# A change to a kernel

A Trainium2 kernel in Tile. Each change is traced through the code before it is run; then its result is given, and at the end why.

## The inputs

From the reference program:

~~~python
D_MODEL = 2048
BATCH = 1
SEQ = 256
DEPTH = 1
FOX_HEAD_DIM = 128
FOX_WIDTH = D_MODEL // 2
FOX_HEADS = FOX_WIDTH // FOX_HEAD_DIM
RWKV_HEAD_DIM = 64
RWKV_WIDTH = D_MODEL // 2
RWKV_HEADS = RWKV_WIDTH // RWKV_HEAD_DIM
DECAY_LORA = max(32, int(round(D_MODEL ** 0.5 * 1.8 / 32)) * 32)
AAA_LORA = max(32, int(round(D_MODEL ** 0.5 * 1.8 / 32)) * 32)
Q_BLOCK = 128
RMS_EPS = 1e-6
GN_EPS = 64e-5
L2_EPS = 1e-12
FOX_SIZES = (FOX_WIDTH, FOX_WIDTH, FOX_WIDTH, FOX_WIDTH, FOX_HEADS)
RWKV_SIZES = (RWKV_WIDTH, RWKV_WIDTH, RWKV_WIDTH, RWKV_WIDTH, DECAY_LORA, AAA_LORA)
FOX_COLS = sum(FOX_SIZES)
RWKV_COLS = sum(RWKV_SIZES)
IN_COLS = FOX_COLS + RWKV_COLS + 2 * D_MODEL
MLA_NOPE = 128
MLA_ROPE = 64
MLA_V = 128
MLA_HEADS = D_MODEL // MLA_V
MLA_Q_RANK = 768
MLA_KV_RANK = 512
MLA_QK = MLA_NOPE + MLA_ROPE
ROPE_THETA = 10000.0
SWA_HEAD_DIM = 64
SWA_HEADS = D_MODEL // SWA_HEAD_DIM
SWA_KV_HEADS = 4
SWA_GROUP = SWA_HEADS // SWA_KV_HEADS
WINDOW = 128
def setup_inputs(seed=0):
    out = dict(first_inputs(seed))
    for name, value in second_inputs(seed + 1).items():
        if name != "x":
            out[name + "_2"] = value
    return out
def setup_inputs(seed=0):
    import zlib
    import numpy as np
    out = dict(_drawn_inputs(seed))
    spreads = {}
    factors = {'rwkv_w2': 8.0,
     'rwkv_a0': 5.82,
     'rwkv_k_k': 5.3,
     'rwkv_k_a': 3.909,
     'rwkv_r_k': 4.783,
     'rwkv_ln_w': 4.603,
     'rwkv_ln_b': 8.0,
     'g_q_lat_2': 6.059,
     'g_kv_lat_2': 2.793,
     'sinks_2': 20.349,
     'conv_b_2': 7.499,
     'rel_bias_2': 5.973}
    for name, (base, spread) in spreads.items():
        noise = np.random.default_rng([zlib.crc32(name.encode()), seed]).standard_normal(out[name].shape)
        drawn = base * np.exp(spread * noise) if base else spread * noise
        out[name] = __import__('jax').numpy.asarray(drawn.astype(out[name].dtype))
    for name, factor in factors.items():
        out[name] = (out[name] * factor).astype(out[name].dtype)
    return out
~~~

## The kernel

This version passes the check below. Parts that the changes do not touch are left out, as marked.

~~~python
import math
from collections import deque
from contextlib import ExitStack
import numpy as np
import concourse.bass as bass
import concourse.tile as tile
from concourse import mybir
F32 = mybir.dt.float32
F32R = mybir.dt.float32r
AF = mybir.ActivationFunctionType
ALU = mybir.AluOpType
AX = mybir.AxisListType
PSUM = bass.MemoryType.PSUM
DRAM = bass.MemoryType.DRAM
D = 2048
S = 256
KT = 16
# ... lines 18 to 39 left out
        o += c
    return d, o
CO, NC0 = _offs(CST)
# ... lines 43 to 48 stand in the diff
POOL_LO = (1, 2)
HOLDX, HOLD2, HOLD3, NORM_SPLIT = True, (9, 15), (9, 15), 2
NORM_MIX = "ADBADBADBADBADBA"
# ... lines 52 to 54 left out
def program(tc, I, O, dbg=None):
# ... lines 56 to 58 left out
    def dump(name, ap):
        if dbg is not None and name in dbg:
            sp.dma_start(dbg[name], ap)
    cpool = es.enter_context(tc.tile_pool(name="cpool", bufs=1))
    stream = es.enter_context(tc.tile_pool(name="stream", bufs=3))
    hpool = es.enter_context(tc.tile_pool(name="hpool", bufs=1))
# ... lines 65 to 68 left out
        return psm.tile([128, 512], F32, tag="mm", name=name)
    def sbank(name="sb"):
        return pss.tile([128, 512], F32, tag="sd", name=name)
    def mm(out, lhsT, rhs, start=True, stop=True):
        pe.matmul(out, lhsT=lhsT, rhs=rhs, start=start, stop=stop)
# ... lines 74 to 77 left out
    st = {"rate": 3}
# ... lines 79 to 99 left out
    def chunk(src, n, fns, posts):
        c = {"src": src, "n": n, "parts": len(fns), "raw": None}
        chunks.append(c)
        for p, (f, q) in enumerate(zip(fns, posts)):
            units.append({"c": c, "p": p, "f": f, "post": q})
# ... lines 105 to 135 stand in the diff
    def block_a(srcs, xf, nw, kn, kc, evac, last=False, norm=False):
        d = {}
# ... lines 138 to 152 stand in the diff
        nlast = int(last)
        for i, src in enumerate(srcs[: nch - nlast]):
            fns = []
            for p in range(2):
                def f(hi, lo, k0=i * kn + p * h):
                    if k0 == 0:
                        d["ps"] = [bank(), bank()]
                    for t in range(2):
                        part(t, k0, hi, lo)
                fns.append(f)
            chunk(src, kn * nw, fns, [None, both if i == nch - 1 else None])
        if nlast:
            cs = []
            for src in srcs[nch - nlast :]:
                c = {"src": src, "n": kn * nw, "parts": 2, "raw": None}
# ... lines 168 to 171 left out
            def f():
                for t in range(2):
                    for i, c in enumerate(cs):
                        for p in range(2):
                            hi, lo = c[p]
                            part(t, (nch - nlast + i) * kn + p * h, hi, lo)
                    evac(t, d["ps"][t])
# ... lines 179 to 187 left out
    ident, blk, one, caus = CC("ident"), CC("blk"), CC("one"), CC("caus")
    mod = cpool.tile([128, 96], F32, name="mod")
    modp = cpool.tile([128, 192], F32, name="modp")
    silc = cpool.tile([128, D], F32, name="silc")
# ... lines 192 to 196 left out
    def split(src, hi, lo):
        act.copy(hi, src)
        dve.tensor_tensor(out=lo, in0=src, in1=hi.bitcast(F32), op=ALU.subtract)
    def rsqrt_small(out, ss, n, scale, eps, p):
        t = p.tile([128, 8], F32, tag="rs_t", name="rs_t", bufs=2)
# ... lines 202 to 213 stand in the diff
            for t in range(2):
                pe.transpose(ps[:, t * 128 : (t + 1) * 128], xn[:, t, k * 128 : (k + 1) * 128], ident)
            kind = NORM_MIX[k]
            x = work.tile([128, S], F32, tag="bh", name="bh", bufs=4)
            if kind == "B":
                last["act"] = act.activation(x, ps[:, :S], AF.Identity, bias=bcol(k), scale=gcol(k))
            else:
                last["dve"] = dve.tensor_scalar(x, ps[:, :S], gcol(k), bcol(k), op0=ALU.mult, op1=ALU.add)
            last["act"] = act.copy(hi[:, k, :], x)
            (dve if kind == "A" else pool).tensor_tensor(out=lo[:, k, :], in0=x, in1=hi[:, k, :].bitcast(F32), op=ALU.subtract)
            if k in marks:
                hold.append((last["act"].ins, last["dve"].ins))
        return last["act"]
    hold = []
    PAR = (slice(0, 64), slice(64, 128))
    x_ap = I["x"].rearrange("(t p) d -> p t d", p=128)
# ... lines 230 to 232 left out
    def start():
        with tc.tile_pool(name="p0", bufs=1) as p0:
            xs = p0.tile([128, 2, D], F32, name="xs")
# ... lines 236 to 245 left out
            sp.dma_start(cst[:, :NCA], I["cst"][:, :NCA])
            st["prefetch"]()
            sp.dma_start(vec, I["vec"])
            sp.dma_start(cst[:, NCA:], I["cst"][:, NCA:])
            for h in range(4):
                x0, x1 = (xs[:, t, h * 512 : (h + 1) * 512] for t in range(2))
                jk = p0.tile([128, 2, 512], F32, tag="jk0", name="jk0", bufs=2)
                act.activation(jk[:, 0, :], x0, AF.Square, accum_out=ss[:, 0, h : h + 1])
                dve.tensor_tensor_reduce(out=jk[:, 1, :], in0=x1, in1=x1, op0=ALU.mult, op1=ALU.add, scale=1.0,
                                         scalar=0.0, accum_out=ss[:, 1, h : h + 1])
# ... lines 256 to 262 stand in the diff
                dve.tensor_scalar(x0, x0, rstd[:, 0:1], None, op0=ALU.mult)
                act.activation(x1, x1, AF.Identity, scale=rstd[:, 1:2])
                for k in range(4 * h, 4 * h + 4):
# ... lines 266 to 269 left out
                    ia = act.activation(hi[:, k, :], ps[:, :S], AF.Identity, scale=g)
                    iv = dve.scalar_tensor_tensor(lo[:, k, :], ps[:, :S], g, hi[:, k, :].bitcast(F32), op0=ALU.mult, op1=ALU.subtract)
                    marks.append((ia.ins, iv.ins))
            hold.extend(marks[k] for k in HOLD0)
# ... lines 274 to 280 stand in the diff
    gb_d = dr.tile([KT, 128, S], F32, name="gb_d")
    def open1():
# ... lines 283 to 287 left out
        pw = B["pw"] = B["w1"].enter_context(tc.tile_pool(name="pw", bufs=1))
        B["c1"] = pw.tile([128, NC1], F32, name="cst1")
        sp.dma_start(B["c1"], I["cst1"])
# ... lines 291 to 303 left out
    def shift_evac(ps, out, i, np_=128):
        act.activation(out, ps[:np_, :S], AF.Identity, scale=omu[:np_, i : i + 1])
        dve.scalar_tensor_tensor(out[:, 1:S], ps[:np_, 0 : S - 1], V("mu", i)[:np_], out[:, 1:S],
                                 op0=ALU.mult, op1=ALU.add)
    def ev_lw(ps):
# ... lines 309 to 322 left out
        def cumsum_cols():
# ... lines 324 to 326 left out
            act.copy(B["cq"].rearrange("p a b -> p (a b)"), psc[:, :16])
            dump("cq", B["cq"])
        defer(cumsum_cols)
        dump("tw", tw)
    def ev_la(ps):
        shift_evac(ps, B["ad"], 33, 96)
        dump("ad", B["ad"])
        bcast_row(silc, I["rows"][0:1, :], D)
        for h in range(8):
            c = slice(h * 256, (h + 1) * 256)
            cth = B["pw"].tile([128, 256], F32, tag="g_sp", name="cth", bufs=2)
            act.activation(cth, silc[:, c], AF.Tanh, scale=0.5)
            dve.tensor_scalar(cth, cth, 0.5, 0.5, op0=ALU.mult, op1=ALU.add)
            dve.tensor_tensor(out=silc[:, c], in0=cth, in1=silc[:, c], op=ALU.mult)
    tile_b(I["wrk"][32], hT, ev_lw)
    tile_b(I["wrk"][33], hT, ev_la)
    def rwkv_group(g, r, kr, vr, zb):
# ... lines 344 to 348 left out
        sp.dma_start(wl, I["lora"][g])
        pl = sbank("pl")
        mm(pl[:, 0:S], wl[:, 0, :], tw)
        mm(pl[:, S:512], wl[:, 1, :], ad)
        yield
        LC = s2("q0", [128, 2, S], "LC")
        EK = s2("q1", [128, 2, S], "EK")
# ... lines 356 to 360 left out
        E, kk = EK[:, 0, :], EK[:, 1, :]
# ... lines 362 to 377 left out
        act.activation(cs, cs, AF.Exp, scale=-1.0)
# ... lines 379 to 386 left out
        act.activation(rn, rn, AF.Exp, scale=-0.5)
# ... lines 388 to 430 left out
        BK = s2("q1", [128, 2, S], "BK")
# ... lines 432 to 439 left out
        for L, src in ((pL, Bh), (pL2, Kh)):
# ... lines 441 to 501 left out
        py = sbank("pY")
# ... lines 503 to 547 left out
        th = EK_th = BK[:, 0, :]
        act.activation(th, zb, AF.Tanh, scale=0.5)
        yield
        dve.tensor_tensor(out=c3(Y), in0=c3(Y), in1=sm[:, 2, :].unsqueeze(2).to_broadcast([128, 4, 64]), op=ALU.mult)
        dve.scalar_tensor_tensor(th, th, 1.0, zb, op0=ALU.add, op1=ALU.mult)
# ... lines 553 to 562 left out
    def mk_group(g):
        grp = {}
        for qi, nm in enumerate("rkvz"):
            def ev(ps, nm=nm, i=qi * 8 + g):
                grp[nm] = B["pw"].tile([128, S], F32, tag="in_" + nm, name="in_" + nm, bufs={"r": 3, "k": 3, "v": 4, "z": 4}[nm])
                shift_evac(ps, grp[nm], i)
                if nm == "z":
                    side.append(rwkv_group(g, grp["r"], grp["k"], grp["v"], grp["z"]))
            tile_b(I["wrk"][qi * 8 + g], hT, ev)
    tb_d = dr.tile([128, 32, 383], F32, name="tb_d")
    def bias_rows(i):
        if i == 0:
# ... lines 575 to 586 left out
            act.copy(tbs, pb[:, :383])
# ... lines 588 to 592 left out
    def softmax_steps(tt, nh, scores, addt, extra_min, extra_den, wk, pv):
# ... lines 594 to 604 left out
        for i in range(nh):
            for qb in range(2):
                n, o = 128 * (qb + 1), 128 * qb
                dve.tensor_tensor_reduce(out=tt[:, i, o : o + n], in0=pss_[i][:, o : o + n], in1=addt(i, qb), op0=ALU.add,
                                         op1=ALU.min, scale=1.0, scalar=3e38,
                                         accum_out=mn[:, 2 * i + qb : 2 * i + qb + 1])
        if extra_min is not None:
            extra_min(mn[:, :nst])
        for i in range(nh):
            for qb in range(2):
                n, o, c = 128 * (qb + 1), 128 * qb, 2 * i + qb
                act.activation(tt[:, i, o : o + n], tt[:, i, o : o + n], AF.Exp, bias=mn[:, c : c + 1],
                               scale=-1.0, accum_out=den[:, c : c + 1])
        yield
        if extra_den is not None:
# ... lines 620 to 632 left out
        for i in range(nh):
            act.copy(tt[:, i, :], pts[i][:, :384])
# ... lines 635 to 655 left out
    for nb in range(2):
        def ev(t, p, nb=nb):
            act.copy(B["vt"][:, t, nb * 512 : (nb + 1) * 512], p)
        block_a([I["wfv"][nb * 4 + c] for c in range(4)], hT, 512, 4, KT, ev)
    def mk_fox(h):
        d = {}
# ... lines 662 to 677 stand in the diff
        def ev(ps, n=n):
            th = B["pw"].tile([128, S], F32, tag="g_sp", name="g_sp", bufs=2)
            act.activation(th, ps[:, :S], AF.Tanh, scale=0.5)
            sp.dma_start(gb_d[n], th)
        tile_b(I["wg1"][KT + n], hT, ev)
    def open_proj():
        drain()
        dump("oa", B["oaf"])
        dump("ob", B["obf"])
# ... lines 687 to 700 stand in the diff
        for i in range(2):
            if n2 == 0:
                for j in range(4 * i, 4 * i + 4):
                    action(lambda j=j: split_o("oa", j))
            def ev(ps, n=2 * n2 + i):
                act.activation(B["t1"][:, n, :], ps[:, :S], AF.Tanh, scale=0.5)
            tile_b(I["wg1"][2 * n2 + i], hT, ev)
        def ev(ps, n):
            dve.scalar_tensor_tensor(B["t1"][:, n, :], B["t1"][:, n, :], 1.0, ps[:, :S], op0=ALU.add, op1=ALU.mult)
# ... lines 710 to 716 stand in the diff
            dve.tensor_tensor(out=gb, in0=gb, in1=t1[:, n, :], op=ALU.add)
            act.activation(m[0][:, n, :], gb, AF.Identity, scale=0.5)
            dve.scalar_tensor_tensor(m[1][:, n, :], gb, 0.5, m[0][:, n, :].bitcast(F32), op0=ALU.mult, op1=ALU.subtract)
        tiles_b(I["wpr"][n2], lambda: B["ob"], 8, 1, [lambda ps, n=2 * n2 + i, f=ev: f(ps, n) for i in range(2)])
    xb_d = dr.tile([2, 128, D], F32, name="xb_d")
    x1_d = dr.tile([2, 128, D], F32, name="x1_d")
    G_d = dr.tile([2, D], F32, name="G_d")
    gs1 = cpool.tile([128, 16], F32, name="gs1")
    gs2 = cpool.tile([128, 16], F32, name="gs2")
    def load_out(nb):
        c = slice(nb * 512, (nb + 1) * 512)
# ... lines 728 to 734 stand in the diff
        pm = B["pm"] = B["w2"].enter_context(tc.tile_pool(name="pm2", bufs=1))
        B["hg"] = pm.tile([128, 2, D], F32, name="hg")
        B["ss"] = pm.tile([128, 2, 2, 4], F32, name="ss")
        B["s"] = pm.tile([128, 2, 8], F32, name="s_n2")
        B["xr"] = pm.tile([128, 2, D], F32, name="xr")
        B["gf"] = pm.tile([128, D], F32, name="gf")
# ... lines 741 to 744 left out
    for nb in range(4):
        def ev(t, p, nb=nb):
            pm, hg, ss = B["pm"], B["hg"], B["ss"]
            c = slice(nb * 512, (nb + 1) * 512)
            xr = B["xr"][:, t, c]
            if t == 0 and nb < 3:
                load_out(nb + 1)
            dve.tensor_tensor(out=hg[:, t, c], in0=p, in1=xr, op=ALU.add)
            jk = pm.tile([128, 512], F32, tag="jk", name="jk", bufs=2)
            act.activation(jk, hg[:, t, c], AF.Square, accum_out=ss[:, t, 0, nb : nb + 1])
            iv = dve.tensor_tensor(out=xr, in0=hg[:, t, c], in1=B["gf"][:, c], op=ALU.mult)
            jk = pm.tile([128, 512], F32, tag="jk", name="jk", bufs=2)
            ia = act.activation(jk, xr, AF.Square, accum_out=ss[:, t, 1, nb : nb + 1])
            if nb < 3:
                return
            if t == 1 and HOLDX:
                hold.append((ia.ins, iv.ins))
            s = B["s"]
            sums, v, r = s[:, t, 0:2], s[:, t, 2:4], s[:, t, 4:6]
            if t == 1:
                scale_rows(0)
            dve.tensor_reduce(out=sums, in_=ss[:, t], axis=AX.X, op=ALU.add)
            dve.scalar_tensor_tensor(v[:, 1:2], sums[:, 0:1], 1e-6, sums[:, 1:2], op0=ALU.mult, op1=ALU.add)
            dve.tensor_scalar(v[:, 1:2], v[:, 1:2], 1.0 / D, 1e-12, op0=ALU.mult, op1=ALU.add)
            pool.tensor_tensor(out=r[:, 1:2], in0=v[:, 1:2], in1=mhalf[:, 0:1], op=ALU.pow)
            rsqrt_small(r[:, 0:1], sums[:, 0:1], 1, 1.0 / D, 1e-6, pm)
            if t == 1:
                scale_rows(1)
        def scale_rows(t):
            for b in range(4):
# ... lines 775 to 778 left out
                else:
                    act.activation(o, x, AF.Identity, scale=r)
        block_a([I["wout"][nb * 4 + kc] for kc in range(4)], lambda: B["m"], 512, 4, KT, ev, nb == 3, nb == 3)
    def second_norm():
        pm, hg = B["pm"], B["hg"]
        end = norm_T(hg, lambda k: gs1[:, k : k + 1], lambda k: mod[:, k : k + 1], pm, HOLD2)
        for t in range(2):
            with tc.issue_after(end.ins):
# ... lines 787 to 793 stand in the diff
    def open2():
        B["b3"] = ExitStack()
        pa = B["b3"].enter_context(tc.tile_pool(name="pa", bufs=1))
        B["o2a"] = pa.tile([128, KT, S], F32, name="o2a")
        B["o2b"] = pa.tile([128, KT, S], F32, name="o2b")
        B["b4"] = ExitStack()
        pl = B["pl"] = B["b4"].enter_context(tc.tile_pool(name="pl", bufs=1))
        nsk = B["nsk"] = pl.tile([128, 32], F32, name="nsk")
        bcast_row(nsk, I["sinks"][0:1, :], 32)
        dve.tensor_scalar(nsk, nsk, -1.0, None, op0=ALU.mult)
        B["ks"] = pl.tile([128, 2, S], F32, name="ks")
# ... lines 805 to 819 stand in the diff
        def swa_pair(qt, kt, hs, half):
            h0 = hs[0]
            pl, ks, vs, nsk, o2b = B["pl"], B["ks"], B["vs"], B["nsk"], B["o2b"]
            Mt = []
            for h in hs:
                M = pl.tile([128, 256], F32, tag="s_M", name="s_M", bufs=6)
# ... lines 826 to 828 left out
            tt = pl.tile([128, 2, 384], F32, tag="a_t", name="a_t", bufs=3)
            R = PAR[half]
            res = {}
            def scores(i, qb, out):
                mm(out, qt[i][R, qb * 128 : (qb + 1) * 128], ks[R, kt, : 128 * (qb + 1)])
# ... lines 834 to 836 left out
            def extra_den(mn, den):
                e = pl.tile([128, 4], F32, tag="s_e", name="s_e", bufs=3)
                ev = e.rearrange("p (a b) -> p a b", b=2)
                v = mn.rearrange("p (a b) -> p a b", b=2)
                pool.tensor_tensor(out=ev, in0=v, in1=nsk[:, h0 : h0 + 2].unsqueeze(2).to_broadcast([128, 2, 2]), op=ALU.subtract)
# ... lines 842 to 851 left out
            yield from softmax_steps(tt, 2, scores, lambda i, qb: Mt[i][:, 256 - 128 * (qb + 1) : 256], extra_min, extra_den, pl, pv)
            act.copy(o2b[:, h0 // 2, :], res["po"][:, :S])
            yield
        for gp in range(2):
            for q in range(4):
                d = {}
                for i in range(2):
                    def ev(ps, d=d, i=i, gp=gp, q=q):
                        t = d[i] = B["pl"].tile([128, S], F32, tag="s_q", name="s_q", bufs=6)
                        act.activation(t, ps[:, :S], AF.Identity, scale=-0.125)
                        if i:
                            ha = gp * 16 + q * 2
                            side.append(swa_pair(d, gp, (ha, ha + 1), 0))
                            side.append(swa_pair(d, gp, (ha + 8, ha + 9), 1))
                    tile_b(I["wsw"][gp * 8 + q * 2 + i], hT, ev)
        def C2(n):
            o, c = C2O[n]
            return B["c2"][:, o : o + c]
        def rope(ps, out, scale):
            pl = B["pl"]
            raw = pl.tile([128, S], F32, tag="rp_raw", name="rp_raw", bufs=2)
            act.activation(raw, ps, AF.Identity, scale=scale)
            pool.tensor_tensor(out=out, in0=raw, in1=C2("cos"), op=ALU.mult)
            def turn():
                pr = sbank("rot")
                mm(pr[:, :S], C2("rot"), raw)
                t1 = pl.tile([128, S], F32, tag="rp_t", name="rp_t", bufs=2)
                dve.tensor_tensor(out=t1, in0=pr[:, :S], in1=C2("sin"), op=ALU.mult)
                dve.tensor_tensor(out=out, in0=out, in1=t1, op=ALU.add)
            defer(turn)
        for base, n, gname, dim in ((6, 4, "g_kv", 512), (0, 6, "g_q", 768)):
            d = {}
            for i in range(n):
                def ev(ps, i=i, d=d, base=base, n=n, gname=gname, dim=dim):
                    pl = B["pl"]
# ... lines 887 to 893 stand in the diff
                        mm(pst[:, :S], one, sq, i == 0, i == n - 1)
                        if i == n - 1:
                            ms = pl.tile([128, S], F32, tag="rp_raw", name="l_ms", bufs=2)
                            rb = pl.tile([128, S], F32, tag="rp_t", name="l_rb", bufs=2)
                            tq = pl.tile([128, S], F32, tag="rp_raw", name="l_tq", bufs=2)
                            dve.tensor_scalar(ms, pst[:, :S], 1.0 / dim, 1e-6, op0=ALU.mult, op1=ALU.add)
                            act.activation(rb, ms, AF.Ln)
                            act.activation(rb, rb, AF.Exp, scale=-0.5)
                            dve.tensor_tensor(out=tq, in0=rb, in1=rb, op=ALU.mult)
                            dve.tensor_tensor(out=tq, in0=tq, in1=ms, op=ALU.mult)
                            dve.tensor_scalar(tq, tq, -0.5, 1.5, op0=ALU.mult, op1=ALU.add)
# ... lines 905 to 916 stand in the diff
            tt = pl.tile([128, 2, 384], F32, tag="a_t", name="a_t", bufs=3)
            res = {}
            def scores(i, qb, out):
                n = 128 * (qb + 1)
                R = PAR[i]
                mm(out, qn[i][:, qb * 128 : (qb + 1) * 128], kn[i][:, :n], True, False)
                mm(out, qr[R, qb * 128 : (qb + 1) * 128], krr[R, :n], False, True)
# ... lines 924 to 929 left out
            yield from softmax_steps(tt, 2, scores, lambda i, qb: caus[:, 256 - 128 * (qb + 1) : 256], None, None, pl, pv)
            act.copy(o2a[:, 2 * hp : 2 * hp + 2, :].rearrange("p a b -> p (a b)"), res["po"])
            yield
        for q4 in range(4):
            d = {"v": [None, None], "k": {}, "r": {}, "q": {}}
            def ev_uv(t, p, d=d):
                for pr in range(2):
# ... lines 937 to 945 stand in the diff
            def ev_q(ps, i, d=d, q4=q4):
                d["q"][i] = B["pl"].tile([128, S], F32, tag="m_q", name="m_q", bufs=5)
                act.activation(d["q"][i], ps[:, :S], AF.Identity, scale=MS)
                if i % 2:
                    pr = i // 2
# ... lines 951 to 957 stand in the diff
        for b, o in ((1, "o2b"), (0, "o2a")):
            def close_attn():
                drain()
                dump("o2a", B["o2a"])
                dump("o2b", B["o2b"])
# ... lines 963 to 969 stand in the diff
                action(close_attn)
            for n in range(KT):
                def ev(ps, n=n, b=b, o=o):
                    th = B["pl"].tile([128, S], F32, tag="rp_raw", name="g2_th", bufs=2)
                    act.activation(th, ps[:, :S], AF.Tanh, scale=0.5)
# ... lines 975 to 981 stand in the diff
                tile_b(I["wg2"][b * KT + n], hT, ev)
        def gate_rows(i, moff, gname, dst, work):
# ... lines 984 to 988 left out
            gt = work.tile([16, 128], F32, tag="gr_t", name="gr_t")
            act.copy(gt, pt[:16, :128])
# ... lines 991 to 997 stand in the diff
            px = B["px"] = B["b3"].enter_context(tc.tile_pool(name="px", bufs=1))
            B["G1"] = px.tile([128, D], F32, name="G1")
            gate_rows(0, 32, "g_post_mix", B["G1"], px)
            B["xb"] = px.tile([128, 2, D], F32, name="xb")
            B["mg"] = px.tile([128, 2, D], F32, name="mg")
            B["xn"] = px.tile([128, 2, D], F32, name="xn")
# ... lines 1004 to 1008 left out
        for nb in range(4):
            def ev(t, p, nb=nb):
# ... lines 1011 to 1021 left out
                rsqrt_small(s[:, t, 1:2], s[:, t, 0:1], 1, 1.0 / D, 1e-6, px)
                if t == 0:
                    return
                for t in range(2):
                    for b in range(4):
                        c = slice(b * 512, (b + 1) * 512)
                        y, x = mg[:, t, c], xb[:, t, c]
                        if t == 0 and b >= X1_DVE:
                            act.activation(y, y, AF.Identity, scale=s[:, t, 1:2])
# ... lines 1031 to 1035 left out
                for t in range(2):
                    dve.tensor_reduce(out=s[:, t, 2:3], in_=ss[:, t, 1], axis=AX.X, op=ALU.add)
                    rsqrt_small(s[:, t, 3:4], s[:, t, 2:3], 1, 1.0 / D, 1e-6, px)
                for b in range(4):
                    c = slice(b * 512, (b + 1) * 512)
                    for t in range(2):
                        if (t + 2 * b) % 8 in XN_ACT:
                            act.activation(B["xn"][:, t, c], mg[:, t, c], AF.Identity, scale=s[:, t, 3:4])
                        else:
                            dve.tensor_scalar(B["xn"][:, t, c], mg[:, t, c], s[:, t, 3:4], None, op0=ALU.mult)
            block_a([I["wo"][nb * 4 + kc] for kc in range(4)], lambda: B["mx"], 512, 4, KT, ev, nb == 3, nb == 3)
        def third_norm():
            px, mg = B["px"], B["mg"]
            norm_T(B["xn"], lambda k: gs2[:, k : k + 1], lambda k: mod[:, 48 + k : 49 + k], px, HOLD3)
# ... lines 1050 to 1056 stand in the diff
        NF = 44
        out_ap = O["out"].rearrange("(t p) d -> p t d", p=128)
# ... lines 1059 to 1065 stand in the diff
        for i in range(NF):
            us = {}
            for b in range(2):
                def ev(ps, i=i, b=b, us=us):
                    pu = B["pu"]
                    j = i + b * NF
                    u = us[b] = pu.tile([128, S], F32, tag=f"u{b}", name="u", bufs=2)
                    act.activation(u, ps[:, :S], AF.Identity, bias=V("cb", j), scale=V("cw2", j))
                    dve.scalar_tensor_tensor(u[:, 1:S], ps[:, 0 : S - 1], V("cw1", j), u[:, 1:S], op0=ALU.mult, op1=ALU.add)
                    dve.scalar_tensor_tensor(u[:, 2:S], ps[:, 0 : S - 2], V("cw0", j), u[:, 2:S], op0=ALU.mult, op1=ALU.add)
                    if b:
                        th = pu.tile([128, S], F32, tag="uth", name="uth", bufs=2)
# ... lines 1078 to 1094 stand in the diff
        for nb in range(4):
            def ev(t, p, nb=nb):
                py, yg, x1, ss = B["py"], B["yg"], B["x1"], B["ss"]
                if t == 0 and 0 < nb < 3:
                    sp.dma_start(x1[:, nb - 1, :], x1_d[nb - 1])
                c = slice(nb * 512, (nb + 1) * 512)
                jk = py.tile([128, 512], F32, tag="jk3", name="jk3", bufs=1)
                act.activation(jk, p, AF.Square, accum_out=ss[:, t, nb : nb + 1])
                dve.tensor_tensor(out=yg[:, t, c], in0=p, in1=B["G2"][:, c], op=ALU.mult)
                if nb < 3:
                    return
                s = B["s"][:, t, :]
                dve.tensor_reduce(out=s[:, 0:1], in_=ss[:, t], axis=AX.X, op=ALU.add)
                rsqrt_small(s[:, 1:2], s[:, 0:1], 1, 1.0 / D, 1e-6, py)
                for b in range(4):
                    c = slice(b * 512, (b + 1) * 512)
                    if b == 0:
                        act.activation(yg[:, t, c], yg[:, t, c], AF.Identity, scale=s[:, 1:2])
                        pool.tensor_tensor(out=yg[:, t, c], in0=yg[:, t, c], in1=x1[:, t, c], op=ALU.add)
                    else:
                        dve.scalar_tensor_tensor(yg[:, t, c], yg[:, t, c], s[:, 1:2], x1[:, t, c], op0=ALU.mult, op1=ALU.add)
                    sp.dma_start(out_ap[:, t, c], yg[:, t, c])
            block_a([I["wdn"][nb * 11 + kc] for kc in range(11)], lambda: B["g"], 512, 4, NF, ev, 2 * (nb == 3))
# ... lines 1118 to 1124 left out
    for i, c in enumerate(chunks):
        if c.get("norm"):
            quiet |= set(range(i - NORM_QUIET[0], i + NORM_QUIET[1]))
    n2, n3 = (i for i, c in enumerate(chunks) if c.get("norm"))
    cnt = {}
    m0 = 0
    for lo, hi, m1 in ((ADA_FIRST, n2 - 1, ADA_CUT[0]), (n2 + 1, n3 - 18, ADA_CUT[1]), (n3 + 2, n3 + 82, 96)):
        slots = [i for i in range(lo, hi) if i not in quiet]
# ... lines 1133 to 1136 left out
    for i, c in enumerate(chunks):
# ... lines 1138 to 1142 left out
    hpos = {(id(e), p): i for i, (e, p) in enumerate(halves)}
    nd = {"dma": 0, "sp": 0}
    def ahead(cur, splits=SPLIT_AHEAD):
        c, p = cur
        at = hpos[(id(c), p)]
        lim = min(len(halves), at + RAW_AHEAD + 1)
        while nd["dma"] < lim:
            e, q = halves[nd["dma"]]
            raw = stream.tile([128, 1024], F32, tag="raw", name="raw", bufs=RAW_BUFS)
            if "ada" in e:
                sp.dma_start(raw, I["wada"][e["ada"]][:, q * 1024 : q * 1024 + 1024])
            else:
                n = e["n"] // 2
                raw = raw[:, :n]
                sp.dma_start(raw, e["src"][:, q * n : q * n + n])
            e[q] = raw
# ... lines 1159 to 1163 left out
        while nd["sp"] <= lim:
            e, q = halves[nd["sp"]]
            raw = e[q]
            if "ada" in e:
                i = 2 * e["ada"] + q
                dve.tensor_tensor_reduce(out=raw, in0=raw, in1=silc[:, q * 1024 : q * 1024 + 1024], op0=ALU.mult, op1=ALU.add,
                                         scale=1.0, scalar=0.0, accum_out=modp[:, i : i + 1])
            else:
                n = e["n"] // 2
                hi = stream.tile([128, 1024], F32R, tag="whi", name="whi", bufs=W_BUFS)[:, :n]
                lo = stream.tile([128, 1024], F32R, tag="wlo", name="wlo", bufs=W_BUFS)[:, :n]
# ... lines 1175 to 1182 left out
    for u in units:
# ... lines 1184 to 1189 left out
        else:
            hi, lo = u["c"][u["p"]]
# ... lines 1192 to 1265 left out
def layout(inp):
    A = {k: np.asarray(v) for k, v in inp.items()}
# ... lines 1268 to 1282 left out
    pf = _tb(A["w_proj_fox"][0], ar(D))
    pr = _tb(A["w_proj_rwkv"][0], ar(D))
# ... lines 1285 to 1294 left out
    for gp in range(2):
# ... lines 1296 to 1305 left out
    for q4 in range(4):
# ... lines 1307 to 1341 left out
def kernel(**inputs):
# ... lines 1343 to 1346 left out
    I = {k: nc.dram_tensor("in_" + k, a.shape, mybir.dt.from_np(a.dtype), kind="ExternalInput").ap() for k, a in arrays.items()}
# ... lines 1348 to 1352 left out
~~~

## The check

Each version is built for the chip and then run in the instruction-level simulator with its race detector on. The run must end, and the outputs must be finite and agree with the reference within bounds. A version can fail by a data race, a semaphore race, a deadlock, NaN or inf, wrong values, a read of memory that it has not written, or a refusal by the build. The simulator fills memory that was never written with NaN and refuses most reads of bytes that still belong to an earlier tile. Tile gives a tile its slot at its first write; tiles of one tag take their slots in the order in which the code first writes them, while other ready work may be reordered; a deadlock over slots is found when the kernel is built.

## Change 1, to the kernel above

~~~diff
--- before.py
+++ after.py
@@ -43,6 +43,7 @@
 C1O, NC1 = _offs(CST1)
 C2O, NC2 = _offs(CST2)
 RAW_BUFS, RAW_AHEAD, SPLIT_AHEAD, W_BUFS = 4, 4, 2, 4
+TOT_BUFS = 4
 ADA_FIRST, ADA_CUT = 8, (50, 84)
 HOLD0 = (4, 11, 15)
 NWARM = 20
@@ -105,31 +106,34 @@
     def action(fn):
         units.append({"c": None, "f": fn, "post": None})
     def mats(ps, hi, lo, x, k0, kn, first, last, off=0):
-        xh, xl = x
         for k in range(kn):
             c = slice(off + k * 128, off + (k + 1) * 128)
-            mm(ps, hi[:, c], xh[:, k0 + k, :], first and k == 0, False)
-            mm(ps, hi[:, c], xl[:, k0 + k, :], False, False)
-            mm(ps, lo[:, c], xh[:, k0 + k, :], False, last and k == kn - 1)
-    def tile_b(src, xf, evac):
+            mm(ps, hi[:, c], x[:, k0 + k].rearrange("p a s -> p (a s)"), first and k == 0, False)
+            mm(ps[:, :S], lo[:, c], x[:, k0 + k, 0, :], False, last and k == kn - 1)
+    def total(ps, into=None):
+        u = stream.tile([128, S], F32, tag="tot", name="tot", bufs=TOT_BUFS) if into is None else into
+        dve.tensor_tensor(out=u, in0=ps[:, :S], in1=ps[:, S:], op=ALU.add)
+        return u
+    def tile_b(src, xf, evac, into=None):
         d = {}
         def f0(hi, lo):
             d["ps"] = bank()
-            mats(d["ps"][:, :S], hi, lo, xf(), 0, 8, True, False)
+            mats(d["ps"], hi, lo, xf(), 0, 8, True, False)
         def f1(hi, lo):
-            mats(d["ps"][:, :S], hi, lo, xf(), 8, 8, False, True)
-        chunk(src, 2048, [f0, f1], [None, lambda: evac(d["ps"])])
-    def tiles_b(src, xf, kn, per, evacs):
+            mats(d["ps"], hi, lo, xf(), 8, 8, False, True)
+        chunk(src, 2048, [f0, f1], [None, lambda: evac(total(d["ps"], into() if into else None))])
+    def tiles_b(src, xf, kn, per, evacs, into=None):
         fns, posts = [], []
         for p in range(2):
             d = {}
             def f(hi, lo, d=d):
                 for i in range(per):
                     d[i] = bank()
-                    mats(d[i][:, :S], hi, lo, xf(), 0, kn, True, True, off=i * kn * 128)
+                    mats(d[i], hi, lo, xf(), 0, kn, True, True, off=i * kn * 128)
             def q(d=d, p=p):
                 for i in range(per):
-                    evacs[p * per + i](d[i])
+                    j = p * per + i
+                    evacs[j](total(d[i], into(j) if into else None))
             fns.append(f)
             posts.append(q)
         chunk(src, 2 * per * kn * 128, fns, posts)
@@ -138,15 +142,15 @@
         h = kn // 2
         nch = len(srcs)
         def part(t, k0, hi, lo):
-            xh, xl = xf()
+            x = xf()
             ts_ = slice(t * 128, (t + 1) * 128)
             o = d["ps"][t][:, :nw]
             for k in range(h):
                 c = slice(k * nw, (k + 1) * nw)
                 kk = k0 + k
-                mm(o, xh[:, kk, ts_], hi[:, c], kk == 0, False)
-                mm(o, xh[:, kk, ts_], lo[:, c], False, False)
-                mm(o, xl[:, kk, ts_], hi[:, c], False, kk == kc - 1)
+                mm(o, x[:, kk, 0, ts_], hi[:, c], kk == 0, False)
+                mm(o, x[:, kk, 0, ts_], lo[:, c], False, False)
+                mm(o, x[:, kk, 1, ts_], hi[:, c], False, kk == kc - 1)
         def both():
             for t in range(2):
                 evac(t, d["ps"][t])
@@ -202,12 +206,14 @@
         dve.tensor_scalar(t[:, :n], ss, scale, eps, op0=ALU.mult, op1=ALU.add)
         pool.tensor_tensor(out=out, in0=t[:, :n], in1=mhalf[:, :n], op=ALU.pow)
     def new_hT():
-        st["hT"] = (hpool.tile([128, KT, S], F32R, tag="hhi", name="hhi"), hpool.tile([128, KT, S], F32R, tag="hlo", name="hlo"))
+        st["hT"] = hpool.tile([128, KT, 2, S], F32R, tag="hx", name="hx")
     def hT():
         return st["hT"]
+    def hilo(x):
+        return x[:, :, 0, :], x[:, :, 1, :]
     def norm_T(xn, gcol, bcol, work, marks):
         new_hT()
-        hi, lo = hT()
+        hi, lo = hT()[:, :, 0, :], hT()[:, :, 1, :]
         last = {}
         for k in range(KT):
             ps = sbank("nt")
@@ -256,7 +262,7 @@
             dve.tensor_reduce(out=s2, in_=ss, axis=AX.X, op=ALU.add)
             rsqrt_small(rstd, s2, 2, 1.0 / D, 1e-6, p0)
             new_hT()
-            hi, lo = hT()
+            hi, lo = hilo(hT())
             marks = []
             for h in range(4):
                 x0, x1 = (xs[:, t, h * 512 : (h + 1) * 512] for t in range(2))
@@ -274,7 +280,7 @@
             dve.tensor_scalar(omu, V("mu", 0, 34), -1.0, 1.0, op0=ALU.mult, op1=ALU.add)
             dve.tensor_scalar(w0h, V("w0", 0, 8), 0.5, None, op0=ALU.mult)
             dve.tensor_scalar(a0h, V("a0", 0, 8), 0.5, None, op0=ALU.mult)
-        dump("h1T", hT()[0].bitcast(F32))
+        dump("h1T", hT()[:, :, 0, :].bitcast(F32))
     action(start)
     B = {}
     cT_d = dr.tile([8, S], F32, name="cT_d")
@@ -662,16 +668,16 @@
         def ev_q(ps):
             d["q"] = B["pw"].tile([128, S], F32, tag="f_q", name="f_q", bufs=2)
             act.activation(d["q"], ps[:, :S], AF.Identity, scale=-(128 ** -0.5))
-        def ev_k(ps):
+        def in_k():
             d["k"] = B["pw"].tile([128, S], F32, tag="f_k", name="f_k", bufs=2)
-            act.copy(d["k"], ps[:, :S])
+            return d["k"]
         def ev_z(ps):
             sz = B["pw"].tile([128, S], F32, tag="f_sz", name="f_sz", bufs=2)
             act.activation(sz, ps[:, :S], AF.Tanh, scale=0.5)
             dve.scalar_tensor_tensor(sz, sz, 1.0, ps[:, :S], op0=ALU.add, op1=ALU.mult)
             side.append(fox_head(h, d["q"], d["k"], sz))
-        for i, e in enumerate((ev_q, ev_k, ev_z)):
-            tile_b(I["wfox"][3 * h + i], hT, e)
+        for i, (e, to) in enumerate(((ev_q, None), (lambda u: None, in_k), (ev_z, None))):
+            tile_b(I["wfox"][3 * h + i], hT, e, to)
     for h in range(8):
         mk_fox(h)
     for n in range(KT):
@@ -687,14 +693,14 @@
         B["w1"].close()
         B["wm"] = ExitStack()
         pmm = B["wm"].enter_context(tc.tile_pool(name="pmm", bufs=1, side="right"))
-        B["m"] = (pmm.tile([128, KT, S], F32R, name="mh"), pmm.tile([128, KT, S], F32R, name="ml"))
+        B["m"] = pmm.tile([128, KT, 2, S], F32R, name="mx1")
         B["w2"] = ExitStack()
         pm = B["pm"] = B["w2"].enter_context(tc.tile_pool(name="pm", bufs=1))
         for nm in ("oa", "ob"):
-            B[nm] = (pm.tile([128, 8, S], F32R, name=nm + "h"), pm.tile([128, 8, S], F32R, name=nm + "l"))
+            B[nm] = pm.tile([128, 8, 2, S], F32R, name=nm + "x")
         B["t1"] = pm.tile([128, KT, S], F32, name="t1")
     def split_o(nm, j):
-        split(B[nm + "f"][:, j, :], B[nm][0][:, j, :], B[nm][1][:, j, :])
+        split(B[nm + "f"][:, j, :], B[nm][:, j, 0, :], B[nm][:, j, 1, :])
     action(open_proj)
     for n2 in range(KT // 2):
         action(lambda j=n2: split_o("ob", j))
@@ -710,7 +716,7 @@
         tiles_b(I["wpf"][n2], lambda: B["oa"], 8, 1, [lambda ps, n=2 * n2 + i, f=ev: f(ps, n) for i in range(2)])
     for n2 in range(KT // 2):
         def ev(ps, n):
-            m, t1 = B["m"], B["t1"]
+            m, t1 = hilo(B["m"]), B["t1"]
             gb = B["pm"].tile([128, S], F32, tag="gb", name="gb", bufs=4)
             sp.dma_start(gb, gb_d[n])
             dve.scalar_tensor_tensor(gb, gb, 1.0, ps[:, :S], op0=ALU.add, op1=ALU.mult)
@@ -728,7 +734,7 @@
         sp.dma_start(B["xr"][:, :, c], x_ap[:, :, c])
         bcast_row(B["gf"][:, c], I["rows"][1:2, c], 512)
     def open_out():
-        dump("m", B["m"][0].bitcast(F32))
+        dump("m", B["m"][:, :, 0, :].bitcast(F32))
         B["w2"].close()
         B["b1"].close()
         B["w2"] = ExitStack()
@@ -787,7 +793,7 @@
                 act.activation(B["xr"][:, t, :], B["xr"][:, t, :], AF.Identity, scale=B["s"][:, t, 4:5])
             sp.dma_start(xb_d[t], B["xr"][:, t, :])
         dump("xb", B["xr"])
-        dump("h2T", hT()[0].bitcast(F32))
+        dump("h2T", hT()[:, :, 0, :].bitcast(F32))
         B["w2"].close()
         B["wm"].close()
     action(second_norm)
@@ -805,15 +811,14 @@
         B["vs"] = pl.tile([128, 2, S], F32, name="vs")
         B["c2"] = pl.tile([128, NC2], F32, name="cst2")
         sp.dma_start(B["c2"], I["cst2"])
-        B["lath"] = pl.tile([128, 10, S], F32R, name="lath")
-        B["latl"] = pl.tile([128, 10, S], F32R, name="latl")
+        B["lat"] = pl.tile([128, 10, 2, S], F32R, name="latx")
         B["krr"] = pl.tile([128, S], F32, name="krr")
     if dbg is not None and "stop1" in dbg:
         pass
     else:
         action(open2)
         for i in range(2):
-            tile_b(I["wsw"][16 + i], hT, lambda ps, i=i: act.copy(B["ks"][:, i, :], ps[:, :S]))
+            tile_b(I["wsw"][16 + i], hT, lambda u: None, lambda i=i: B["ks"][:, i, :])
         def ev_v(t, p):
             act.copy(B["vs"][:, t, :], p[:, :256])
         block_a([I["wsv"][c] for c in range(2)], hT, 256, 8, KT, ev_v)
@@ -887,7 +892,6 @@
                     if i == 0:
                         d["ss"] = sbank("lss")
                     lat, pst = B["o2a"][:, base : base + n, :], d["ss"]
-                    act.copy(lat[:, i, :], ps[:, :S])
                     sq = pl.tile([128, S], F32, tag="rp_t", name="l_sq", bufs=2)
                     act.activation(sq, ps[:, :S], AF.Square)
                     def total():
@@ -905,12 +909,12 @@
                             dve.tensor_tensor(out=rb, in0=rb, in1=tq, op=ALU.mult)
                             for j in range(n):
                                 dve.scalar_tensor_tensor(lat[:, j, :], lat[:, j, :], V(gname, j), rb, op0=ALU.mult, op1=ALU.mult)
-                                split(lat[:, j, :], B["lath"][:, base + j, :], B["latl"][:, base + j, :])
+                                split(lat[:, j, :], B["lat"][:, base + j, 0, :], B["lat"][:, base + j, 1, :])
                     defer(total)
-                tile_b(I["wlat"][base + i], hT, ev)
+                tile_b(I["wlat"][base + i], hT, ev, lambda i=i, base=base: B["o2a"][:, base + i, :])
         tile_b(I["wlat"][10], hT, lambda ps: rope(ps[:, :S], B["krr"], 1.0))
-        cqn = lambda: (B["lath"][:, 0:6, :], B["latl"][:, 0:6, :])
-        ckn = lambda: (B["lath"][:, 6:10, :], B["latl"][:, 6:10, :])
+        cqn = lambda: B["lat"][:, 0:6]
+        ckn = lambda: B["lat"][:, 6:10]
         MS = -(192 ** -0.5)
         def mla_pair(hp, qn, qr, kn, v):
             pl, krr, o2a = B["pl"], B["krr"], B["o2a"]
@@ -937,9 +941,9 @@
                     if t == 0:
                         d["v"][pr] = B["pl"].tile([128, 2, 256], F32, tag="m_v", name="m_v", bufs=3)
                     act.copy(d["v"][pr][:, t, :], p[:, pr * 256 : pr * 256 + 256])
-            def ev_k(ps, i, d=d):
+            def in_k(i, d=d):
                 d["k"][i] = B["pl"].tile([128, S], F32, tag="m_k", name="m_k", bufs=6)
-                act.copy(d["k"][i], ps[:, :S])
+                return d["k"][i]
             def ev_r(ps, i, d=d):
                 d["r"][i] = B["pl"].tile([128, S], F32, tag="m_r", name="m_r", bufs=3)
                 rope(ps[:, :S], d["r"][i], MS)
@@ -951,7 +955,7 @@
                     side.append(mla_pair(2 * q4 + pr, [d["q"][i - 1], d["q"][i]], d["r"][pr],
                                          [d["k"][2 * pr], d["k"][2 * pr + 1]], d["v"][pr]))
             block_a([I["wuv"][q4]], ckn, 512, 4, 4, ev_uv)
-            tiles_b(I["wuk"][q4], ckn, 4, 2, [lambda ps, i=i, f=ev_k: f(ps, i) for i in range(4)])
+            tiles_b(I["wuk"][q4], ckn, 4, 2, [lambda u: None] * 4, in_k)
             tiles_b(I["wuq"][3 * q4], cqn, 6, 1, [lambda ps, i=i, f=ev_r: f(ps, i) for i in range(2)])
             for pr in range(2):
                 tiles_b(I["wuq"][3 * q4 + 1 + pr], cqn, 6, 1, [lambda ps, i=2 * pr + i, f=ev_q: f(ps, i) for i in range(2)])
@@ -963,7 +967,7 @@
                 B["b4"].close()
                 B["b2"] = ExitStack()
                 pmx = B["b2"].enter_context(tc.tile_pool(name="pmx", bufs=1, side="right"))
-                B["mx"] = (pmx.tile([128, KT, S], F32R, name="mxh"), pmx.tile([128, KT, S], F32R, name="mxl"))
+                B["mx"] = pmx.tile([128, KT, 2, S], F32R, name="mix")
                 B["b4"] = ExitStack()
                 B["pl"] = B["b4"].enter_context(tc.tile_pool(name="pg", bufs=1))
             if b == 0:
@@ -975,7 +979,7 @@
                     ot = B[o][:, n, :]
                     dve.scalar_tensor_tensor(ot, th, 1.0, ot, op0=ALU.add, op1=ALU.mult)
                     if b == 0:
-                        mx, gs = B["mx"], ot
+                        mx, gs = hilo(B["mx"]), ot
                         dve.tensor_tensor(out=gs, in0=gs, in1=B["o2b"][:, n, :], op=ALU.add)
                         act.activation(mx[0][:, n, :], gs, AF.Identity, scale=0.5)
                         dve.scalar_tensor_tensor(mx[1][:, n, :], gs, 0.5, mx[0][:, n, :].bitcast(F32), op0=ALU.mult, op1=ALU.subtract)
@@ -991,7 +995,7 @@
             sp.dma_start(G_d[i].rearrange("(a b) -> a b", b=128), gt)
             bcast_row(dst, G_d[i : i + 1, :], D)
         def open_o():
-            dump("mx", B["mx"][0].bitcast(F32))
+            dump("mx", B["mx"][:, :, 0, :].bitcast(F32))
             B["b4"].close()
             B["b3"].close()
             B["b3"] = ExitStack()
@@ -1050,7 +1054,7 @@
             for t in range(2):
                 sp.dma_start(x1_d[t], mg[:, t, :])
             dump("x1", mg)
-            dump("h3T", hT()[0].bitcast(F32))
+            dump("h3T", hT()[:, :, 0, :].bitcast(F32))
             B["b3"].close()
             B["b2"].close()
         action(third_norm)
@@ -1059,7 +1063,7 @@
         def open_f():
             B["b5"] = ExitStack()
             pf = B["b5"].enter_context(tc.tile_pool(name="pf", bufs=1))
-            B["g"] = (pf.tile([128, NF, S], F32R, name="gh"), pf.tile([128, NF, S], F32R, name="gl"))
+            B["g"] = pf.tile([128, NF, 2, S], F32R, name="gx")
             B["b6"] = ExitStack()
             B["pu"] = B["b6"].enter_context(tc.tile_pool(name="pu", bufs=1))
         action(open_f)
@@ -1078,17 +1082,17 @@
                         act.activation(th, us[0], AF.Tanh, scale=0.5)
                         dve.scalar_tensor_tensor(th, th, 1.0, us[0], op0=ALU.add, op1=ALU.mult)
                         dve.scalar_tensor_tensor(th, th, 0.5, u, op0=ALU.mult, op1=ALU.mult)
-                        split(th, B["g"][0][:, i, :], B["g"][1][:, i, :])
+                        split(th, B["g"][:, i, 0, :], B["g"][:, i, 1, :])
                 tile_b(I["wup"][2 * i + b], hT, ev)
         def open_d():
-            dump("g", B["g"][0].bitcast(F32))
+            dump("g", B["g"][:, :, 0, :].bitcast(F32))
             B["b6"].close()
             B["b6"] = ExitStack()
             py = B["py"] = B["b6"].enter_context(tc.tile_pool(name="py", bufs=1))
             B["G2"] = py.tile([128, D], F32, name="G2")
             gate_rows(1, 80, "g_post_ffn", B["G2"], py)
-            B["yg"] = hpool.tile([128, 2, D], F32, tag="hhi", name="yg")
-            B["x1"] = hpool.tile([128, 2, D], F32, tag="hlo", name="x1")
+            yx = hpool.tile([128, 2, 2, D], F32, tag="hx", name="yx")
+            B["yg"], B["x1"] = yx[:, 0], yx[:, 1]
             B["ss"] = py.tile([128, 2, 4], F32, name="ss3")
             B["s"] = py.tile([128, 2, 2], F32, name="s_n4")
         action(open_d)
~~~

### Trace

1. Hunks in order.
- Constants: `TOT_BUFS = 4`.
- `mats`/`tile_b`/`tiles_b`: one `[128, 512]` moving operand, full-bank PSUM groups, new `total` with tag "tot", and an `into` callback.
- `part` in `block_a`: indices into the merged tile.
- `new_hT`, `hilo`, `norm_T`, `start`: tags "hhi"/"hlo" become "hx".
- `mk_fox`: `in_k` allocates "f_k".
- `open_proj`, `split_o`, wpr `ev`, `open_out`, dumps: merged m, oa, ob.
- `open2`: "lat" replaces lath/latl; `ks` is filled through `into`; the latent copy is removed; `cqn`/`ckn` are slices.
- `in_k` for "m_k"; `mx` merged; `g` merged; `yg`/`x1` are halves of one "hx" tile.

2. Does the new product keep the three terms? For k=0 of a 16-block tile, `mm(ps, hi[:, c], x[:, k0 + k].rearrange("p a s -> p (a s)"), first and k == 0, False)` has stationary [128,128] and moving [128, 2·256=512]. Columns 0..255 get hi·xh, and columns 256..511 get hi·xl. Then `mm(ps[:, :S], lo[:, c], x[:, k0 + k, 0, :], False, ...)` adds lo·xh to columns 0..255. Trips k0+k = 7, 8 and 15 add again: `f0` passes last=False, and `f1` passes first=False and starts at 8. The terms are complete once the two halves are summed.

3. Is the 512-column write legal? 512 × 4 = 2048 bytes, exactly one bank, and `bank()` returns `[128, 512]`. The moving limit is 128×512. The pair dimension is contiguous (a stride 256, s stride 1), so the rearrange merges cleanly.

4. Do the written-bits work out? The start matmul at k=0 clears the bank and sets all 512 columns; the lo matmul at k=0 finds columns 0..255 set and accumulates. The right half never receives a matmul with stop set. The Trainium skill's PSUM page states that `last_mm` has no observable effect on hardware, and allows a synchronised read of a partial sum. Columns 256..511 are written by the 512-column hi matmuls before `total` reads them.

5. In `tiles_b` with per=2 (wuk), `off=i * kn * 128` gives 0 and 512 for kn=4, and each i has its own bank. In `q`, j = p*2+i runs 0,1,2,3, matching the old evac index. `in_k(j)` stores `d["k"][j]` and returns it, and `total` writes it. The key tiles have a writer before `mla_pair` is appended by a later evac.

6. The evacuation is `dve.tensor_tensor(out=u, in0=ps[:, :S], in1=ps[:, S:], op=ALU.add)`. Where do its operands live? `ps` is `d["ps"]` or `d[i]`, both from `bank()`, whose body `psm.tile([128, 512], F32, tag="mm", name=name)` is the matmul output and so must be PSUM. Both tensor inputs of one VectorE instruction are thus PSUM, in the same bank. The Trainium skill, "PSUM — Partial Sum Buffer", says a VectorE instruction may take at most one tensor input from PSUM, and that with two the second is read as zeros without an error. The exceptions there are pointer scalars and the MATCH_VALUE_LOAD pairs; `in1` is a [128,256] tensor, so neither applies.

7. Does the printed kernel contain a counterpart that shows the form is accepted? `softmax_steps` has in0 from `pss_` and in1 from `addt`, which in the printed calls is `Mt` or `caus` in SBUF. `scalar_tensor_tensor(sz, sz, 1.0, ps[:, :S])` pairs SBUF with PSUM. `norm_T` pairs PSUM with `hi`. `shift_evac` formerly read PSUM plus its SBUF output. None has two PSUM tensors. The new form stands alone and breaks a stated operand rule.

8. What follows if it is executed with zeros for in1? `u` = hi·xh + lo·xh, and the whole hi·xl term is lost. This happens in every `tile_b` and `tiles_b`: first wrk[32], last wup. The result is finite and has F32R-rounded activations, the error the hi/lo split was made to remove. The size against the bound cannot be computed from the printed lines. If the builder checks operands, it stops at the first such instruction, issued for wrk[32], before any value exists.

9. "tot" ring: 4 slots × 256 × 4 = 4096 bytes more per partition. The total cannot be formed with the pools left out. Each printed evac reads `u` within its own call: `shift_evac`, `ev_q`, the tanh evacs, and `rope`, which copies to `raw` before `defer`. No printed evac keeps `u` for a deferred step, so slots return in order.

10. Latent path: `into` gives `B["o2a"][:, base + i, :]`, and `lat` is the same base slice. `total` writes slice base+i, then `act.activation(sq, ps[:, :S], AF.Square)` reads it. The nested `def total()` in `ev` is local to `ev`, whereas the lambda in `tile_b` resolves the outer one, so no name clash arises. The in-place rescale comes later under `defer`, and Tile sees the overlap.

11. Merged tiles: hx is 16·2·256·4 = 32768 bytes, equal to the former two 16384-byte tiles. `yx` is 2·2·2048·4 = 32768 bytes, the same. `yx[:, 0]` and `yx[:, 1]` are [128,2,D] as before. The "hx" slot (one in hpool, bufs=1) passes to `yx` at its first write, in the wdn evacs after the wup readers. g stays 44·2·256·4 = 90112 bytes. `B["lat"][:, 6:10]` indexed by 0..3 hits the slots filled for base 6, and 0:6 the base-0 ones.

12. `block_a` through `x[:, kk, 0, ts_]` and `x[:, kk, 1, ts_]` gives [128,128] stationary slices with the same three terms. Its evacs, such as `act.copy(B["vt"]...)`, still read one PSUM tensor and do not call `total`.

13. Forecast. The layout, the rings and the indices hold. The single fault is certain on every schedule: the `total` add takes two PSUM tensor inputs. It is met first as an operand the hardware rules forbid, which a builder check would refuse. Failing that check, the second input reads as zeros and the lost hi·xl term gives wrong finite values. Refusal ranks first because it would come before any value is computed; no printed line shows the builder's check, so wrong values remain the second possibility.

Verdict before the run: the build refuses it (chance of passing: 17 in 100).

### Result

The version was refused by the build.

~~~text
AssertionError: tensor_tensor: in0 and in1 cannot both be in PSUM; an instruction reads at most one non-scalar input from PSUM (copy one to SBUF first)
  line 1354, in kernel: program(tc, I, O)
  line 1200, in program: u["post"]()
  line 124, in <lambda>: chunk(src, 2048, [f0, f1], [None, lambda: evac(total(d["ps"], into() if into else None))])
  line 115, in total: dve.tensor_tensor(out=u, in0=ps[:, :S], in1=ps[:, S:], op=ALU.add)
~~~

## Trying a fix

Step 6 found it: the message's `in0` and `in1` are `ps[:, :S]` and `ps[:, S:]` of one `bank()`, and line 115 is the add in `total`. One half must reach SBUF first; `u` can hold it, and this covers every caller.

~~~diff
--- before.py
+++ after.py
@@ -113,5 +113,6 @@
     def total(ps, into=None):
         u = stream.tile([128, S], F32, tag="tot", name="tot", bufs=TOT_BUFS) if into is None else into
-        dve.tensor_tensor(out=u, in0=ps[:, :S], in1=ps[:, S:], op=ALU.add)
+        act.copy(u, ps[:, S:])
+        dve.tensor_tensor(out=u, in0=ps[:, :S], in1=u, op=ALU.add)
         return u
     def tile_b(src, xf, evac, into=None):
~~~

The add now has one PSUM input and one SBUF input, and all three product terms survive. Its output covers exactly the elements of `in1`, and Tile orders copy before add. No tile is added. What remains are matters the refusal hid: 4096 bytes of "tot" in a total that cannot be formed here, and left-out evacuations that might keep or slice `u` differently. These weigh moderately. Chance of passing: 80 in 100.

The patched version passed the check.

The run confirms that the refusal is gone and that the check finds no second fault behind it; the patched version was not run on a chip. The patch cures the fault: `in1` is now an SBUF tensor and hi·xl still enters the sum. It gives up the single-instruction evacuation, since `act.copy` now precedes each add, also where `into` had replaced a copy. Both callers use `total`, so no other printed place needs mending.

## Why change 1 failed

The deciding rule is that one VectorE instruction may take at most one tensor input from PSUM; the Trainium skill's PSUM page gives it and the builder enforces it. Before the change, TensorE itself summed the three products into the same 256 columns, so each evacuation read one PSUM tensor. Moving hi·xl to columns of its own left that last addition to VectorE.

On a chip. The build refuses this version, so no program exists and nothing reaches a chip.

The trace in hindsight. The forecast was right. Step 6 decided it by locating both operands of the add in PSUM and testing them against the page's exceptions. One detail of step 7 is false: `norm_T` subtracts `hi` from `x`, a tile of the `work` pool, and the instruction that pairs PSUM with `hi` is the `scalar_tensor_tensor` in `start`. The conclusion of step 7 stands. Steps 3 and 6 tie `bank()` to the printed `psm.tile` body although its header is left out; the message confirms that the inputs are in PSUM. The result settles step 13's doubt whether the builder checks this. The lost hi·xl term of step 8 was never run. The patched version keeps the full-bank groups, the merged tiles and the "tot" ring, and the check found no fault in them.

To carry over. When a change gives a VectorE instruction two tensor inputs, for instance to add two partial sums that matmuls left in PSUM, check where both live: at most one may be in PSUM, whether they share a bank or not. Copy the other to SBUF first, or let the matmuls accumulate the sum.
